# A change to a kernel

A Trainium2 kernel in raw Bass. Each change is traced through the code before it is run; then its result is given, and at the end why.

## The inputs

From the reference program:

~~~python
D_MODEL = 2048
BATCH = 1
SEQ = 256
DEPTH = 2
N_EVEN = (DEPTH + 1) // 2
N_ODD = DEPTH // 2
GLA_HEADS = 4
GLA_DK = 128
GLA_DV = 256
GLA_GATE_RANK = 16
GLA_TAU = 16.0
GLA_CHUNK = 64
DIL_PAIRS = ((128, 1), (512, 4), (2048, 16))
DIL_GROUPS = len(DIL_PAIRS)
DIL_HEADS = 4
DIL_HEAD_DIM = 128
DIL_BLOCK = 128
MLSTM_HEADS = 4
MLSTM_DQK = 128
MLSTM_DV = 256
MLSTM_CONV = 4
MLSTM_CHUNK = 64
MLA_HEADS = 8
MLA_Q_RANK = 512
MLA_KV_RANK = 512
MLA_NOPE = 128
MLA_ROPE = 64
MLA_DV = 128
ROPE_THETA = 10000.0
ATTN_BLOCK = 128
FFN_HIDDEN = -((-8 * D_MODEL) // (3 * 256)) * 256
DEEPNORM_ALPHA = (2.0 * DEPTH) ** 0.25
DEEPNORM_BETA = (8.0 * DEPTH) ** -0.25
GLA_QK_W = GLA_HEADS * GLA_DK
GLA_V_W = GLA_HEADS * GLA_DV
DIL_W = DIL_GROUPS * DIL_HEADS * DIL_HEAD_DIM
EVEN_SPLITS = (GLA_QK_W, GLA_QK_W, GLA_V_W, GLA_GATE_RANK, GLA_V_W, DIL_W, DIL_W, DIL_W)
EVEN_IN = sum(EVEN_SPLITS)
EVEN_OUT = GLA_V_W + DIL_HEADS * DIL_HEAD_DIM
MQK_W = MLSTM_HEADS * MLSTM_DQK
def setup_inputs(seed=0):
    out = dict(first_inputs(seed))
    for name, value in second_inputs(seed + 1).items():
        if name != "x":
            out[name + "_2"] = value
    return out
def setup_inputs(seed=0):
    import zlib
    import numpy as np
    out = dict(_drawn_inputs(seed))
    spreads = {}
    factors = {'even_gla_bg': 6.011,
     'even_gla_norm_g': 8.0,
     'odd_conv_b': 8.0,
     'odd_mlstm_bi': 64.0,
     'odd_mlstm_norm_g': 111.268,
     'odd_mla_qnorm_g': 8.0,
     'odd_mla_kvnorm_g': 8.0,
     'ssm_lam_re_2': 200.0,
     'ssm_lam_im_2': 36.944,
     'ssm_log_dt_2': 42.504,
     'ssm_b_re_2': 51.008,
     'ssm_b_im_2': 51.752,
     'ssm_c_re_2': 50.016,
     'ssm_c_im_2': 51.064,
     'b_glu_2': 2.671,
     'na_rpb_2': 2.883}
    for name, (base, spread) in spreads.items():
        noise = np.random.default_rng([zlib.crc32(name.encode()), seed]).standard_normal(out[name].shape)
        drawn = base * np.exp(spread * noise) if base else spread * noise
        out[name] = __import__('jax').numpy.asarray(drawn.astype(out[name].dtype))
    for name, factor in factors.items():
        out[name] = (out[name] * factor).astype(out[name].dtype)
    return out
~~~

## The kernel

This version passes the check below. Parts that the changes do not touch are left out, as marked.

~~~python
from collections import Counter
from contextlib import ExitStack, contextmanager
import math
import numpy as np
import concourse.bass as bass
from concourse import mybir
F32 = mybir.dt.float32
F32R = mybir.dt.float32r
I32 = mybir.dt.int32
ACT = mybir.ActivationFunctionType
ALU = mybir.AluOpType
AX_X = mybir.AxisListType.X
P = 128
TOK = 256
TT = TOK // P
D = 2048
KT_D = D // P
BLK = 512
# ... lines 19 to 21 left out
CHUNK = 64
# ... lines 23 to 36 left out
class Count:
# ... lines 38 to 40 left out
        self.per = {}
        self.end = 0
        self.base = 0
        self.side = None
# ... lines 45 to 47 left out
    def stage(self, side):
        self.base, self.side = self.n["unit"], side
        self.base_block = self.n["block"] + 4
    def beside(self):
        if self.side is not None:
            self.side(self.n["unit"] - self.base - 1)
    def until(self, unit):
        return self.now("unit", unit - self.n["unit"])
    def freed(self, block):
        v = block // 2 + 1
        return v if self.i is None else v + self.i * (self.per["block"] // 2)
# ... lines 59 to 75 left out
def units_of(kts, cols):
    most = max(1, UNIT // cols)
    n = -(-kts // most)
    size = -(-kts // n)
    return [(k, min(size, kts - k)) for k in range(0, kts, size)]
def build(nc, A, out, upto=99):
    ctx = ExitStack()
    base = -(-nc.sbuf_base // 64) * 64
# ... lines 84 to 93 left out
    SCR = 20480
    aT_hi = at("act_hi", SCR, [P, KT_D, TOK], F32R)
    aT_lo = at("act_lo", SCR + 4096, [P, KT_D, TOK], F32R)
    hT_hi = at("hid_hi", SCR + 8192, [P, 8, TOK], F32R)
    hT_lo = at("hid_lo", SCR + 10240, [P, 8, TOK], F32R)
# ... lines 99 to 104 left out
    def scr(off, shape, dt=F32):
        n_view[0] += 1
        assert off + int(np.prod(shape[1:])) <= 12288
        return at(f"scratch_{n_view[0]}", SCR + off, shape, dt)
# ... lines 109 to 117 left out
    lo_ready = sem("lo_ready")
    w_used = sem("w_used")
    acc_free = [sem("acc_free0"), sem("acc_free1")]
# ... lines 121 to 136 left out
    def unit_load(sp, c, src, cols):
# ... lines 138 to 140 left out
        if u >= RAW_SLOTS:
            sp.wait_ge(lo_ready, c.now("unit", 1 - RAW_SLOTS))
# ... lines 143 to 149 left out
    def unit_hi(act, c, size):
        u = c.n["unit"]
        act.wait_ge(landed[u % RAW_SLOTS], c.now("unit", RAW_SLOTS, RAW_SLOTS, 16))
        if u >= SPLIT_SLOTS:
            act.wait_ge(w_used, c.now("unit", 1 - SPLIT_SLOTS))
        nc.scalar.copy(w_hi[:, u % SPLIT_SLOTS, :size], raw[:, u % RAW_SLOTS, :size]).then_inc(hi_ready, 1)
        c.n["unit"] += 1
    def unit_lo(dve, c, size):
        u = c.n["unit"]
        dve.wait_ge(hi_ready, c.now("unit", 1))
# ... lines 160 to 162 left out
    def block_split(one, eng, c, kts, cols, between=None):
        us = units_of(kts, cols)
        for j, (_, nk) in enumerate(us):
            if between is not None and j == (len(us) + 1) // 2:
                between()
                between = None
            one(eng, c, nk * cols)
            c.beside()
        c.end = c.n["unit"]
        c.n["block"] += 1
        if between is not None:
            between()
    def block_mm(pe, c, kts, cols, hi, lo, k0=0, stands=None):
        b = c.n["block"]
        pair = b % 2
        if b >= 2:
            pe.wait_ge(acc_free[pair], c.freed(b - 2))
        for k, nk in units_of(kts, cols):
            s = c.n["unit"] % SPLIT_SLOTS
            if stands is not None:
                stands(k // 2)
            pe.wait_ge(lo_ready, c.now("unit", 1))
            for j in range(nk):
                wh = w_hi[:, s, j * cols:(j + 1) * cols]
                wl = w_lo[:, s, j * cols:(j + 1) * cols]
                for m in range(TT):
                    ah = hi[:, k0 + k + j, m * P:(m + 1) * P]
                    al = lo[:, k0 + k + j, m * P:(m + 1) * P]
                    o = psum[:, 2 * pair + m, :cols]
                    nc.tensor.matmul(o, ah, wh, start=(k + j == 0), stop=False)
                    nc.tensor.matmul(o, ah, wl, start=False, stop=False)
                    last = nc.tensor.matmul(o, al, wh, start=False, stop=(k + j == kts - 1))
            last.then_inc(w_used, 1)
            c.n["unit"] += 1
            c.beside()
        c.n["block"] += 1
    def evac_at(eng, c, e, block, do):
        eng.wait_ge(w_used, c.base + e + 1)
# ... lines 201 to 203 left out
        last.then_inc(acc_free[pair], 1)
    def narrow_mm(pe, c, cols):
        pair = c.n["block"] % 2
        pe.wait_ge(acc_free[pair], c.freed(c.n["block"] - 2))
        o = psum[:cols, 2 * pair, :TOK]
        for k, nk in units_of(KT_D, cols):
            s = c.n["unit"] % SPLIT_SLOTS
            pe.wait_ge(lo_ready, c.now("unit", 1))
# ... lines 212 to 221 left out
    def evac(eng, c, end, block, dst, do):
        eng.wait_ge(w_used, c.until(end))
# ... lines 224 to 226 left out
        last.then_inc(acc_free[pair], 1)
# ... lines 228 to 238 left out
    def turn_take_hi(act, c, dst):
        act.wait_ge(turned, c.now("turn", 1))
        t = c.n["turn"]
        nc.scalar.copy(dst, psum[:, 4 + t % 2, :]).then_inc(turn_hi, 1)
        c.n["turn"] += 1
        c.n["split_turn"] += 1
    def turn_take_lo(dve, c, dst, hi):
        dve.wait_ge(turn_hi, c.now("split_turn", 1))
        t = c.n["turn"]
        nc.vector.tensor_tensor(dst, psum[:, 4 + t % 2, :], hi.bitcast(F32), ALU.subtract).then_inc(turn_free[t % 2], 1)
        c.n["turn"] += 1
        c.n["split_turn"] += 1
    def gained_hi(act, c, k, gain, hi=aT_hi):
        act.wait_ge(turned, c.now("turn", 1))
        t = c.n["turn"]
        for j in range(2):
            last = nc.scalar.activation(hi[:, k + j, :], psum[:, 4 + t % 2, j * TOK:(j + 1) * TOK], ACT.Copy,
                                        scale=gain[:, j:j + 1])
# ... lines 257 to 259 left out
    def gained_lo(dve, c, k, gain, hi=aT_hi, lo=aT_lo):
        dve.wait_ge(turn_hi, c.now("split_turn", 1))
        t = c.n["turn"]
        for j in range(2):
            last = nc.vector.scalar_tensor_tensor(
                out=lo[:, k + j, :], in0=psum[:, 4 + t % 2, j * TOK:(j + 1) * TOK], scalar=gain[:, j:j + 1],
                in1=hi[:, k + j, :].bitcast(F32), op0=ALU.mult, op1=ALU.subtract)
# ... lines 267 to 281 left out
    def take_act_hi(act, c, hi, kts, k0=0):
        for k in range(0, kts, 2):
            turn_take_hi(act, c, hi[:, k0 + k:k0 + k + 2, :].rearrange("p k t -> p (k t)"))
    def take_act_lo(dve, c, hi, lo, kts, k0=0):
        for k in range(0, kts, 2):
            turn_take_lo(dve, c, lo[:, k0 + k:k0 + k + 2, :].rearrange("p k t -> p (k t)"),
                         hi[:, k0 + k:k0 + k + 2, :].rearrange("p k t -> p (k t)"))
    LEAD = KT_D // 2
    LEAD_EARLY = 2
    def lead_early(one, eng, c):
        for _ in range(LEAD_EARLY):
            one(eng, c, UNIT)
    def lead_split(one, eng, c, take, prepare=None):
        if prepare is not None:
            prepare(0)
            prepare(1)
        for u in range(LEAD):
            if prepare is not None and u in (2, 4):
# ... lines 300 to 304 left out
        c.end = c.n["unit"]
        c.n["block"] += 1
    def lead_hi(act, c, gain=None, also=None):
        def take(k):
            if gain is None:
                turn_take_hi(act, c, aT_hi[:, k, :].rearrange("p k t -> p (k t)"))
            else:
                gained_hi(act, c, k.start, gain[:, k])
            if also is not None:
                also(k.start // 2)
        lead_split(unit_hi, act, c, take)
    def lead_lo(dve, c, prepare, gain=None):
        def take(k):
            if gain is None:
                turn_take_lo(dve, c, aT_lo[:, k, :].rearrange("p k t -> p (k t)"), aT_hi[:, k, :].rearrange("p k t -> p (k t)"))
            else:
                gained_lo(dve, c, k.start, gain[:, k])
        lead_split(unit_lo, dve, c, take, prepare)
    def second_block(c, e):
        first = c.base_block
        if e < 72 - 8:
            return first + (e + 16) // 8
        return first + 10 + (e - 64) // 2
    def second_stage(eng, c, one):
        block_split(one, eng, c, KT_D, BLK)
        block_split(one, eng, c, KT_D, BLK)
        for _ in range(8):
            block_split(one, eng, c, KT_D, BLK)
        for _ in range(17):
            block_split(one, eng, c, 4, BLK)
        c.side = None
    def lead_mm(pe, c, src, stands):
# ... lines 337 to 344 left out
        if b >= 2:
            pe.wait_ge(acc_free[pair], c.freed(b - 2))
        for u in range(LEAD):
# ... lines 348 to 350 left out
            pe.wait_ge(lo_ready, c.now("unit", 1))
            s = c.n["unit"] % SPLIT_SLOTS
            for j in range(2):
                wh, wl = (w[:, s, j * BLK:(j + 1) * BLK] for w in (w_hi, w_lo))
                for m in range(TT):
                    ah, al = (a[:, 2 * u + j, m * P:(m + 1) * P] for a in (aT_hi, aT_lo))
# ... lines 357 to 361 left out
            c.n["unit"] += 1
# ... lines 363 to 385 left out
    ln_vec = [[big(o, [P, D]), big(o + D, [P, D])] for o in (12544, 10784, 10912, 10240)]
# ... lines 387 to 417 left out
    def block_at(c, e):
        return c.base_block + sum(e >= end for end in c.ends)
    def mixer_stage(c, side, ends):
        c.stage(side)
        c.base -= LEAD
        c.base_block = c.n["block"] - 1
        c.ends = ends
    def taken(eng, c, e):
        b = block_at(c, e)
        eng.wait_ge(acc_free[b % 2], c.freed(b))
    def mixer_splits(one, eng, c, blocks):
        for kts, cols in blocks:
            block_split(one, eng, c, kts, cols)
# ... lines 431 to 497 left out
    def latent_item(i):
        h, m = i // 2, i % 2
        q, nk, r = slice(m * P, (m + 1) * P), P * (m + 1), slice(64 * (h % 2), 64 * (h % 2) + 64)
        return {"i": i, "n": 8 + i, "sc": l_sc, "pt": l_pt, "stat": l_stat, "cols": nk,
                "pairs": [(lqT[:, h, q], lkT[:, h, :nk]), (lqrT[r, h // 2, q], lkrT[r, :nk])],
                "add": mla_mask[:, 128:256] if m == 0 else mla_mask[:, :], "scale": 192 ** -0.5,
# ... lines 504 to 515 left out
    vs = [big(13312, [P, TT, BLK]), big(6144, [P, TT, BLK]), mv]
    acc = [big(o, [P, TT, BLK]) for o in (11264, 12288, 13312, 5120)]
    acc_last = big(4096, [P, TT, BLK])
    zeros = big(6144, [P, 256])
    y_ssm = big(14336, [P, TT, BLK])
    t_glu = big(15360, [P, TT, BLK])
# ... lines 522 to 528 stand in the diff
    par = big(19456, [P, 22, GJ])
    bst = big(2048, [P, 2, 6144])[:, :, 0:2048].rearrange("p r (n s e) -> p r n s e", s=T4, e=16)
    braw = big(4096, [P, 2, GJ, 16])
    bbar = big(5120, [P, 2, GJ, 16])
    coef = [big(o, [P, 2, GJ, 16]) for o in (4096, 10240)]
    part_a = big(6144, [P, 2, GJ, 16])
# ... lines 535 to 542 left out
    ux = scr(8192, [NCH, GJ, T4, 16])
    hs = scr(8192, [P, NCH, 2, GJ])
# ... lines 545 to 562 left out
    acc_y = big(4096, [P, TT, D])
    SEC_COLS = [3072, 0, 1024, 2048, 512, 1536, 2560, 3584]
    def sec_item(i):
        g, h, m = i // 8, i % 8 // 2, i % 2
        q = slice(m * P, (m + 1) * P)
        return {"i": i, "n": 24 + i, "sc": n_sc, "pt": n_pt, "stat": n_stat, "cols": TOK,
                "pairs": [(qT[g][:, h, q], kT[g][:, h, :])], "add": bias[:, i % 4, :] if g < 2 else zeros[:], "scale": 1.0,
# ... lines 570 to 594 left out
    def item_act(act, c, it):
        i, n, cols = it["i"], it["n"], it["cols"]
        least, total, _ = item_stat(it)
        def exp():
            act.wait_ge(att_scaled, n + 1)
            of = it["sc"][:, i % 2, :cols]
            nc.scalar.activation(of, of, ACT.Exp, bias=least, scale=-1.0, accum_out=total).then_inc(att_exped, 1)
# ... lines 602 to 606 left out
    def item_dve(dve, c, it):
        i, n, cols = it["i"], it["n"], it["cols"]
        least, total, inv = item_stat(it)
        def scale():
# ... lines 611 to 613 left out
            nc.vector.tensor_tensor_reduce(it["sc"][:, i % 2, :cols], psum[:, 6, 0:cols], it["add"], -it["scale"], 3e38,
# ... lines 615 to 618 left out
            nc.vector.tensor_scalar(it["out"], psum[:, 7, 0:P], inv, None, ALU.mult).then_inc(att_done, 1)
        return scale, finish
    def sec_starts(v):
        return {**{31 + i: i for i in range(8)}, **{54 + i: 8 + i for i in range(8)}, **{68 + i: 16 + i for i in range(8)}}.get(v)
    def ffn(which):
        if which < 2:
# ... lines 625 to 631 stand in the diff
    def fused(E, link, out, in0, scalar, in1, op0, op1, tmp):
        if tmp is None:
            return E.scalar_tensor_tensor(out=out, in0=in0, scalar=scalar, in1=in1, op0=op0, op1=op1)
        link(E.tensor_scalar(tmp, in0, scalar, None, op0))
        return E.tensor_tensor(out, tmp, in1, op1)
    def turns_of(E, link, ang_, whole, turn_, tmp=None):
# ... lines 638 to 648 left out
    def ssm_tables(pool, pc):
# ... lines 650 to 680 left out
        first, second = slice(0, 64), slice(64, 128)
        pool.wait_ge(ready("ssm_b"), 16 * 8)
        src = braw
        for k in range(T4):
            dst = coef[k % 2] if k else bbar
            times(dst, src, 0 if k else 2, 1 if k else 4, (ALU.subtract, ALU.add))
            for ri in range(2):
                G.tensor_copy(bst[first, ri, :, T4 - 1 - k, :], dst[first, ri, :, :])
# ... lines 689 to 694 left out
        for k in range(T4):
            dst = coef[k % 2]
            times(dst, src, 0, 1, (ALU.add, ALU.subtract))
            for ri in range(2):
                G.tensor_copy(cout[first, ri, :, k, :], dst[first, ri, :, :])
# ... lines 700 to 703 left out
    block = ctx.enter_context(nc.Block())
    @block.sync
    def _(sp):
        c = Count()
        def hidden(which):
            w1, w2, n, cols, kts = ffn(which)
            def step(ch, first=False):
                for col in cols(ch):
                    block_load(sp, c, w1, 0, KT_D, col, BLK)
                if not first:
                    for j in range(4):
                        block_load(sp, c, w2, (ch - 1) * kts * P, kts, j * BLK, BLK)
            step(0, True)
            step(1)
            at_ch = 2
            for trips in loops_of(which, n):
                if at_ch > 2:
                    step(at_ch)
                    at_ch += 1
# ... lines 723 to 728 stand in the diff
        for k, nk in units_of(KT_D, BLK):
            if k % 4 == 0:
                for m in range(TT):
                    col = slice(k * P, (k + 4) * P)
                    sp.dma_start(x[:, m, col], A["x"][0, m * P:(m + 1) * P, col]).then_inc(ready(f"x_in{k // 4}"), 16)
# ... lines 734 to 738 left out
        for row, kts in ((0, 8), (1024, 4)):
# ... lines 740 to 758 left out
        if upto >= 5:
            block_load(sp, c, A["w_mem_kv_2"][0], 0, KT_D, 0, BLK)
            block_load(sp, c, A["w_mem_kv_2"][0], 0, KT_D, BLK, BLK)
            def beside_loads(u):
# ... lines 763 to 769 left out
                if i is not None:
# ... lines 771 to 773 left out
            c.stage(beside_loads)
# ... lines 775 to 784 left out
            c.stage(None)
# ... lines 786 to 794 left out
    def _(pool):
# ... lines 796 to 802 left out
        for dst, src in ((wg2[:], A["even_gla_wg2"][0]), (gla_bg[:], A["l_gla_bg"]), (restart[:], A["c_restart"]),
                         (chunk_pred[:], A["c_chunk_pred"]), (dil_mask[:], A["c_dil_mask"])):
# ... lines 805 to 807 left out
        def vectors(n, which, layer):
            name = f"vec{n}"
            spread(ln_vec[n][0][:], A[f"{which}_g"][layer:layer + 1, :]).then_inc(ready(name), 16)
            spread(ln_vec[n][1][:], A[f"{which}_b"][layer:layer + 1, :]).then_inc(ready(name), 16)
# ... lines 812 to 890 left out
    def _(act):
# ... lines 892 to 894 left out
        def blocks_only(n, kts):
            for _ in range(n):
                block_split(unit_hi, act, c, kts, BLK)
        def layer_norm(n):
            if upto > n:
                lead_early(unit_hi, act, c)
# ... lines 901 to 904 left out
        def square_quarter(src, q, away=dump):
            for m in range(TT):
                col = slice(q * BLK, (q + 1) * BLK)
                last = A_(away[:, m, col], src[:, m, col], ACT.Square, accum_out=sumsq[:, 4 * m + q:4 * m + q + 1])
            last.then_inc(ready("squared"), 1)
        def row_rms(k):
            act.wait_ge(ready("square_sum"), k)
            root(rms[:, 0:2], rms[:, 2:4], eps6, 1 / D).then_inc(ready("row_rms"), 1)
# ... lines 913 to 940 left out
        def root(dst, src, eps_, scale=1.0):
            return A_(dst, src, ACT.Sqrt, bias=eps_, scale=scale)
        def squares(src, dst, away=None):
# ... lines 944 to 946 left out
            away = psum[:, 6 + k % 2, :] if away is None else away[:, k % 2, :]
# ... lines 948 to 954 left out
        def odd_act(u):
# ... lines 956 to 972 left out
            if e == 17:
                act.wait_ge(w_used, c.base + 18)
                nc.scalar.copy(tail_T[:], psum[:72, 2 * (b % 2), :TOK]).then_inc(acc_free[b % 2], 1)
            if e == 19:
                tail_turn.append(c.n["turn"])
                act_turn(act, c, lqkv[:, :, 1016:1088])
            if e in (18, 20, 22, 23):
# ... lines 980 to 982 left out
                gained_hi(act, c, k, (qn_g if k < 4 else kvn_g)[:, k % 4:k % 4 + 2], hT_hi)
# ... lines 984 to 1046 left out
            if e == 64:
                act.wait_ge(ready("ml_rows"), 1)
                for n in range(4):
                    ch = slice(n * CHUNK, (n + 1) * CHUNK)
# ... lines 1051 to 1086 left out
        def even_act(u):
# ... lines 1088 to 1095 left out
            if e == 16:
                act.wait_ge(w_used, c.base + 17)
                nc.scalar.copy(g1T[:], psum[:16, 2 * (b % 2), :TOK]).then_inc(acc_free[b % 2], 1)
# ... lines 1099 to 1106 left out
            if e == 21:
                act_link(c, A_(ge[:], ge[:], ACT.Exp, scale=-1.0))
            if e == 22:
                A_(ge[:], ge[:], ACT.Ln, bias=one).then_inc(ready("gla_soft"), 1)
            if e == 25:
                act.wait_ge(ready("gla_b"), 1)
                A_(ge[:], gb[:], ACT.Exp, scale=1 / 16).then_inc(ready("gla_e"), 1)
            if e == 26:
                A_(gla_a[:], gb[:], ACT.Exp, scale=-1 / 16).then_inc(ready("gla_e"), 1)
                A_(gdec[:], gb[:].rearrange("p (n l) -> p n l", l=CHUNK)[:, :, CHUNK - 1], ACT.Exp, scale=1 / 16).then_inc(ready("gla_e"), 1)
            if e == 27:
                act.wait_ge(ready("gla_end"), 1)
                A_(gke[:], gke[:], ACT.Exp, scale=1 / 16).then_inc(ready("gla_e"), 1)
# ... lines 1120 to 1136 left out
            if 62 <= e < 66:
                if e == 62:
                    act.wait_ge(ready("even_small"), 16 * 6)
                gained_hi(act, c, 2 * (e - 62), gla_g, hT_hi)
# ... lines 1141 to 1149 left out
            if 0 <= i < 8 and e % 2 == 0:
                least, total, _ = (d_stat[:, k, i:i + 1] for k in range(3))
                act.wait_ge(att_scaled, i + 1)
                of = d_sc[:, i % 2, 0:384 * (i % 2 + 1)]
                A_(of, of, ACT.Exp, bias=least, scale=-1.0, accum_out=total).then_inc(att_exped, 1)
            if wide_turn(e) is not None:
                i, (t0, _) = wide_turn(e)
                act_turn(act, c, wide_pt(i, t0, 3))
            if e in (128, 133):
                k = 2 * (128, 133).index(e)
                turn_take_hi(act, c, aT_hi[:, k:k + 2, :].rearrange("p k t -> p (k t)"))
        def second_act(u):
            e = u - 4
            t = c.n["turn"]
            b0 = 0 if e < -16 else second_block(c, e)
# ... lines 1165 to 1177 left out
            if e == -16:
# ... lines 1179 to 1181 left out
                root(mem_rs, mem_rs, eps6, 1 / D).then_inc(ready("mem_root"), 1)
# ... lines 1183 to 1189 left out
            if e == -9:
                act.wait_ge(ready("mem_scale"), 1)
                evac_at(act, c, e, b0, lambda m, o: A_(tok_rows[:, m, :], o, ACT.Copy, scale=mem_rs[:, m:m + 1]))
# ... lines 1193 to 1196 left out
            if e == -1:
                evac_at(act, c, e, b0, lambda m, o: A_(mv[:, m, :], o, ACT.Copy, scale=mem_rs[:, m:m + 1]))
            if e == -3:
                act.wait_ge(ready("x_sum"), 1)
                root(x_rs, x_rs, eps6, 1 / D).then_inc(ready("x_root"), 1)
            if e == 7:
                act.wait_ge(ready("x_scale"), 1)
                evac_at(act, c, e, b0, lambda m, o: A_(tok_rows[:, m, :], o, ACT.Copy, scale=x_rs[:, m:m + 1]))
# ... lines 1205 to 1213 left out
            if e in (15, 23, 39, 47, 63):
                scale = x_rs if e in (23, 47) else x_rsq
                if e == 15:
                    act.wait_ge(ready("ssm_ux"), 16 * TT * T4)
                evac_at(act, c, e, b0, lambda m, o: A_(tok_rows[:, m, :], o, ACT.Copy, scale=scale[:, m:m + 1]))
            if e in (31, 55):
                evac_at(act, c, e, b0, lambda m, o: A_(vs[e // 55][:, m, :], o, ACT.Copy, scale=x_rs[:, m:m + 1]))
# ... lines 1221 to 1233 left out
            if i is not None:
                item_act(act, c, sec_item(i))[0]()
            i = sec_starts(e - 2)
            if i is not None:
# ... lines 1238 to 1269 left out
            if e in (65, 67, 69, 71):
                evac_at(act, c, e, b0, lambda m, o: nc.scalar.copy(acc[(e - 65) // 2][:, m, :], o))
# ... lines 1272 to 1274 left out
            if e in (75, 76):
                k = 12 + 2 * (e - 75)
                turn_take_hi(act, c, aT_hi[:, k:k + 2, :].rearrange("p k t -> p (k t)"))
# ... lines 1278 to 1290 left out
            if e in (92, 94, 96, 98):
# ... lines 1292 to 1296 left out
                if q == 3:
                    act.wait_ge(ready("post_sum"), 1)
                    root(post_sum, post_sum, eps6, 1 / D).then_inc(ready("post_root"), 1)
# ... lines 1300 to 1306 left out
        def hidden(which):
            w1, w2, n, cols, kts = ffn(which)
            r, h = ft_r[which // 2], ft_h[which // 2]
            def take_block(end, b, col, before):
                if which < 2:
                    if before is not None:
                        act.wait_ge(acc_free[before % 2], c.freed(before))
                    evac(act, c, end, b, lambda m: r[:, m, :], lambda m, o, s: A_(o, s, ACT.Silu))
                else:
                    if c.n["hidden_h"]:
                        act.wait_ge(ready("hidden_h"), c.now("hidden_h"))
                    evac(act, c, end, b, lambda m: r[:, m, :], lambda m, o, s: A_(o, s, ACT.Relu, scale=mlp_rs[:, m:m + 1]))
                    act.wait_ge(acc_free[b % 2], c.freed(b))
# ... lines 1320 to 1323 left out
            def step(ch, last_second=None, also=None):
                def beside(u):
                    if also is not None:
                        also(u)
                    if 6 <= u < 6 + kts // 2:
                        k = 2 * (u - 6)
                        turn_take_hi(act, c, hT_hi[:, k:k + 2, :].rearrange("p k t -> p (k t)"))
                start = c.n["block"]
                if last_second is None:
                    start -= 1
                else:
                    c.stage(beside)
                    block_split(unit_hi, act, c, KT_D, BLK)
                end0 = c.end
                def mid():
                    take_block(end0, start, 0, last_second)
                block_split(unit_hi, act, c, KT_D, BLK, mid)
                end1 = c.end
                second = (lambda: take_block(end1, start + 1, BLK, None)) if which == 2 else None
                if last_second is None:
                    if second:
                        second()
                else:
                    for j in range(4):
                        block_split(unit_hi, act, c, kts, BLK, second if j == 0 else None)
                    c.stage(None)
            step(0)
            step(1, c.n["block"] - 1, ssm_first if which == 1 else None)
            for n_loop, trips in enumerate(loops_of(which, n)):
                if n_loop:
# ... lines 1354 to 1376 stand in the diff
        mixer_splits(unit_hi, act, c, EVEN_BLOCKS)
        blocks_only(4, 4)
        c.stage(None)
        layer_norm(1)
        if upto >= 2:
            hidden(0)
            layer_norm(2)
        if upto >= 3:
            mixer_stage(c, odd_act, ODD_ENDS)
            mixer_splits(unit_hi, act, c, ODD_BLOCKS)
            blocks_only(4, 8)
            c.stage(None)
# ... lines 1389 to 1391 left out
        if upto >= 5:
            second_stage(act, c, unit_hi)
        if upto >= 6:
            for u in (98, 99):
                unit_hi(act, c, UNIT)
# ... lines 1397 to 1401 left out
            root(mlp_rs, mlp_rs, eps6, 1 / D).then_inc(ready("mlp_root"), 1)
# ... lines 1403 to 1406 left out
    def _(dve):
# ... lines 1408 to 1412 left out
        def add_out(end, b, dst, j, scale=None):
            def do(m, o, s):
                if scale is None:
                    return TENS(o, o, s, ALU.add)
                return STT(out=o, in0=o, scalar=scale, in1=s, op0=ALU.mult, op1=ALU.add)
            return lambda: evac(dve, c, end, b, lambda m: dst[:, m, j * BLK:(j + 1) * BLK], do)
        def with_stats(add, b, j):
            def go():
                add()
                dve.wait_ge(acc_free[b % 2], c.freed(b))
                for m in range(TT):
                    last = V.bn_stats(stats[:, m, :, :].rearrange("p c s -> p (c s)")[:, 6 * j:6 * j + 6],
# ... lines 1425 to 1439 stand in the diff
                last = V.bn_aggr(mean_var[:, m, :], stats[:, m, :, :].rearrange("p c s -> p (c s)"))
            last.then_inc(ready("ln_stats"), 1)
            dve.wait_ge(ready("ln_stats"), n)
        def ln_quarter(n, q):
            g, b = ln_vec[n - 1]
            if q == 0:
# ... lines 1446 to 1472 left out
        def add_normed(k, g, g_ready):
            row_rms(k)
            dve.wait_ge(ready(g_ready), 16)
            for q in range(4):
                col = slice(q * BLK, (q + 1) * BLK)
                for m in range(TT):
                    last = STT(out=acc_y[:, m, col], in0=acc_y[:, m, col], scalar=rms[:, m:m + 1], in1=g[:, col],
                               op0=ALU.mult, op1=ALU.mult)
# ... lines 1481 to 1487 stand in the diff
            c.n["done"] += 1
        def even_dve(u):
            e = u - 4
            b = block_at(c, e)
            if e in (9, 10, 17, 18, 31, 32, 58, 59, 66, 67, 74, 75, 82, 83, 90, 91, 98, 99):
# ... lines 1493 to 1546 left out
            if 62 <= e < 66:
                gained_lo(dve, c, 2 * (e - 62), gla_g, hT_hi, hT_lo)
            if wide_turn(e) is not None:
# ... lines 1550 to 1566 left out
            if e in (128, 133):
                k = 2 * (128, 133).index(e)
                turn_take_lo(dve, c, aT_lo[:, k:k + 2, :].rearrange("p k t -> p (k t)"),
                             aT_hi[:, k:k + 2, :].rearrange("p k t -> p (k t)"))
# ... lines 1571 to 1593 left out
        def odd_dve(u):
# ... lines 1595 to 1610 left out
            if e in (18, 20, 22, 23):
                k = {18: 0, 20: 2, 22: 4, 23: 6}[e]
                gained_lo(dve, c, k, (qn_g if k < 4 else kvn_g)[:, k % 4:k % 4 + 2], hT_hi, hT_lo)
# ... lines 1614 to 1662 left out
            if e in (58, 61, 65, 70):
                k = 2 * (58, 61, 65, 70).index(e)
                turn_take_lo(dve, c, hT_lo[:, k:k + 2, :].rearrange("p k t -> p (k t)"),
                             hT_hi[:, k:k + 2, :].rearrange("p k t -> p (k t)"))
# ... lines 1667 to 1702 left out
            if e in (60, 61):
                for n in (2 * e - 120, 2 * e - 119):
                    ch = slice(n * CHUNK, (n + 1) * CHUNK)
                    last = (n + 1) * CHUNK - 1
                    link(V.tensor_tensor_scan(rows[:, R_M, ch], zrow[:], rows[:, R_A, ch], m_prev[:, n:n + 1], ALU.add, ALU.max))
# ... lines 1708 to 1778 left out
        def second_dve(u):
            e = u - 4
            b0 = 0 if e < -16 else second_block(c, e)
            if -20 <= e < -12:
                gained_lo(dve, c, 2 * (e + 20), g_mem[:, 2 * (e + 20):2 * (e + 20) + 2])
# ... lines 1784 to 1790 stand in the diff
            if e in (-15, -13, -11, -9):
                ln_quarter(4, (e + 15) // 2)
            if e == -14:
                dve.wait_ge(ready("mem_root"), 1)
                V.reciprocal(mem_rs, mem_rs).then_inc(ready("mem_scale"), 1)
# ... lines 1796 to 1829 left out
            if i is not None:
# ... lines 1831 to 1833 left out
            if i is not None:
# ... lines 1835 to 1838 left out
            if i is not None:
# ... lines 1840 to 1853 left out
            if e in (73, 75, 77, 79):
                to = acc[(e - 73) // 2]
                evac_at(dve, c, e, b0, lambda m, o: TENS(to[:, m, :], to[:, m, :], o, ALU.add))
            if e in (75, 76):
                k = 12 + 2 * (e - 75)
                turn_take_lo(dve, c, aT_lo[:, k:k + 2, :].rearrange("p k t -> p (k t)"),
                             aT_hi[:, k:k + 2, :].rearrange("p k t -> p (k t)"))
            if e == 81:
                dve.wait_ge(ready("b_glu_in"), 16)
                evac_at(dve, c, e, b0, lambda m, o: TENS(t_glu[:, m, :], o, b_glu[:], ALU.add))
# ... lines 1864 to 1874 left out
            if e in (83, 85, 87, 89, 91, 93, 95, 97):
                q = (e - 83) // 2 % 4
                to, ratio = acc[q], (mq_ratio if e < 91 else ys_ratio)
                evac_at(dve, c, e, b0, lambda m, o: STT(out=to[:, m, :], in0=o, scalar=ratio[:, m:m + 1], in1=to[:, m, :],
# ... lines 1879 to 1923 left out
        def hidden(which):
            w1, w2, n, cols, kts = ffn(which)
            r, h = ft_r[which // 2], ft_h[which // 2]
            dst = x if which < 2 else acc_y
            tail = slice(3 * BLK, 4 * BLK)
            if which < 2:
# ... lines 1930 to 1932 left out
            else:
                last = V.memset(acc_y[:, :, tail], 0.0)
            link(last)
            def take_second(end, b):
                dve.wait_ge(acc_free[(b - 1) % 2], c.freed(b - 1))
                evac(dve, c, end, b, lambda m: h[:, m, :], lambda m, o, s: TENS(o, r[:, m, :], s, ALU.mult))
            def first_out(end, b, j):
                if which < 2:
# ... lines 1941 to 1948 stand in the diff
                        k = 2 * (u - 6)
                        turn_take_lo(dve, c, hT_lo[:, k:k + 2, :].rearrange("p k t -> p (k t)"),
                                     hT_hi[:, k:k + 2, :].rearrange("p k t -> p (k t)"))
                start = c.n["block"]
                if ch is None:
                    start -= 1
                else:
                    c.stage(beside)
                    block_split(unit_lo, dve, c, KT_D, BLK, before)
                block_split(unit_lo, dve, c, KT_D, BLK)
                end1 = c.end
                if ch is None:
                    return lambda: take_second(end1, start + 1)
                out_ = (lambda: take_second(end1, start + 1)) if which < 2 else None
                for j in range(4):
                    block_split(unit_lo, dve, c, kts, BLK, out_)
                    e, b = c.end, c.n["block"] - 1
                    out_ = first_out(e, b, j) if first_outs and j < 3 else add_out(e, b, dst, j)
                c.stage(None)
                return out_
            after = step(None, None, False)
            after = step(1, after if which < 2 else None, True)
            if which == 1:
                ssm_ratio()
            for n_loop, trips in enumerate(loops_of(which, n)):
                if n_loop:
                    step(2, add_out(c.end, c.n["block"] - 1, dst, 3), False, True)
# ... lines 1976 to 2000 stand in the diff
        mixer_splits(unit_lo, dve, c, EVEN_BLOCKS)
        residual(4, 1, None)
        c.stage(None)
        layer_norm(1)
        if upto >= 2:
            hidden(0)
            layer_norm(2)
        if upto >= 3:
            mixer_stage(c, odd_dve, ODD_ENDS)
            mixer_splits(unit_lo, dve, c, ODD_BLOCKS)
            residual(8, 3, None)
            c.stage(None)
# ... lines 2013 to 2015 left out
        if upto >= 5:
            second_stage(dve, c, unit_lo)
        if upto >= 6:
            for u in (98, 99):
                unit_lo(dve, c, UNIT)
# ... lines 2021 to 2031 left out
    def _(pe):
# ... lines 2033 to 2043 left out
        def block_taken(e):
            b = second_block(c, e)
            pe.wait_ge(acc_free[b % 2], c.freed(b))
        def tiles(src, k):
            turn(pe, c, [src[:, m, (k + j) * P:(k + j + 1) * P] for j in range(2) for m in range(TT)])
        def even_pe(v):
# ... lines 2050 to 2100 left out
            if 62 <= v < 66:
                h = v - 62
                pe.wait_ge(ready("gla_done"), h + 1)
                latent_turns.append(c.n["turn"])
                tiles(g_o, 2 * h)
            if wide_turn(v) is not None:
# ... lines 2107 to 2142 left out
        def odd_pe(v):
# ... lines 2144 to 2170 left out
            if v in (58, 61, 65, 70):
                h = 2 * (58, 61, 65, 70).index(v)
                pe.wait_ge(att_done, 8 + 2 * h + 4)
                latent_turns.append(c.n["turn"])
# ... lines 2175 to 2247 left out
        def second_pe(v):
            if -20 <= v < -12:
# ... lines 2250 to 2252 left out
                lead_turns.append(c.n["turn"])
# ... lines 2254 to 2259 left out
            if -8 <= v < 0:
                k = 2 * (v + 8)
                pe.wait_ge(ready("x_quarter"), 12 + k // 4 + 1)
                lead_turns.append(c.n["turn"])
# ... lines 2264 to 2288 left out
            if i is not None:
# ... lines 2290 to 2293 left out
            if i is not None:
                item_pe(pe, c, sec_item(i))[1]()
            i = sec_starts(v - 3)
            if i is not None:
# ... lines 2298 to 2343 left out
        def hidden(which):
            w1, w2, n, cols, kts = ffn(which)
            h = ft_h[which // 2]
            def hidden_stands(second, times):
                if which < 2:
                    pe.wait_ge(acc_free[second % 2], c.freed(second))
                else:
                    pe.wait_ge(ready("hidden_h"), times)
            def turn_hidden(k):
                turn(pe, c, [h[:, m, (k + j) * P:(k + j + 1) * P] for j in range(2) for m in range(TT)])
            def step(second, times, also=None):
                def beside(u):
                    if also is not None:
                        also(u)
                    if 2 <= u < 2 + kts // 2:
                        if u == 2:
                            hidden_stands(second, times)
                        turn_hidden(2 * (u - 2))
                if second is not None:
                    c.stage(beside)
                    block_mm(pe, c, KT_D, BLK, aT_hi, aT_lo)
                block_mm(pe, c, KT_D, BLK, aT_hi, aT_lo)
                if second is not None:
                    pe.wait_ge(turn_free[0], c.now("turn", 1, 2))
                    pe.wait_ge(turn_free[1], c.now("turn", 0, 2))
                    for _ in range(4):
                        block_mm(pe, c, kts, BLK, hT_hi, hT_lo)
                    c.stage(None)
            step(None, 0)
            step(c.n["block"] - 1, 2)
            for n_loop, trips in enumerate(loops_of(which, n)):
                if n_loop:
# ... lines 2376 to 2390 stand in the diff
        lead_mm(pe, c, of_x, lambda q: pe.wait_ge(ready(f"x_in{q}"), 16 * TT))
        mixer_stage(c, even_pe, EVEN_ENDS)
        block_mm(pe, c, KT_D, BLK, aT_hi, aT_lo)
        narrow_mm(pe, c, 16)
        for _ in range(13):
            block_mm(pe, c, KT_D, BLK, aT_hi, aT_lo)
# ... lines 2397 to 2399 left out
        for _ in range(4):
            block_mm(pe, c, 8, BLK, hT_hi, hT_lo)
        all_turned()
        c.stage(None)
        for _ in range(4):
            block_mm(pe, c, 4, BLK, aT_hi, aT_lo)
# ... lines 2406 to 2408 left out
        if upto >= 3:
            lead_mm(pe, c, of_x, lambda q: pe.wait_ge(ready("x_quarter"), 4 + q + 1))
            mixer_stage(c, odd_pe, ODD_ENDS)
            block_mm(pe, c, KT_D, BLK, aT_hi, aT_lo)
            narrow_mm(pe, c, 72)
            block_mm(pe, c, KT_D, BLK, aT_hi, aT_lo)
            all_turned()
            for k0, n in ((0, 3), (4, 4)):
                for _ in range(n):
                    block_mm(pe, c, 4, BLK, hT_hi, hT_lo, k0)
            for _ in range(5):
                block_mm(pe, c, KT_D, BLK, aT_hi, aT_lo)
            for t in latent_turns:
                turn_stands(pe, t)
            for _ in range(4):
                block_mm(pe, c, 8, BLK, hT_hi, hT_lo)
            all_turned()
            c.stage(None)
            for _ in range(4):
                block_mm(pe, c, 8, BLK, aT_hi, aT_lo)
# ... lines 2429 to 2431 left out
        if upto >= 5:
            block_mm(pe, c, KT_D, BLK, aT_hi, aT_lo, 0, batch_stands)
            block_mm(pe, c, KT_D, BLK, aT_hi, aT_lo)
            block_mm(pe, c, KT_D, BLK, aT_hi, aT_lo, 0, lambda u: batch_stands(8 + u))
            for _ in range(7):
                block_mm(pe, c, KT_D, BLK, aT_hi, aT_lo)
            for k0, n in ((0, 4), (4, 4), (12, 1), (8, 4), (0, 4)):
                all_turned()
                for _ in range(n):
                    block_mm(pe, c, 4, BLK, aT_hi, aT_lo, k0)
            c.stage(None)
# ... lines 2443 to 2446 left out
def program(nc, shapes, dtypes, upto=99):
    aps = {n[3:]: nc.dram_tensor(n, shapes[n], dtypes[n], kind="ExternalInput").ap() for n in shapes}
    out = nc.dram_tensor("out_x", (1, TOK, D), F32, kind="ExternalOutput").ap()
    build(nc, aps, out, upto)
def tables():
# ... lines 2452 to 2458 left out
    for m in range(TT):
        q = np.arange(P)[:, None] + m * P
        k = np.arange(P * (m + 1))[None, :]
        for window, dilation in ((128, 1), (512, 4), (2048, 16)):
            ok = (k <= q) & ((q - k) % dilation == 0) & (q - k <= window)
            parts.append(np.where(ok, 0.0, NEG).astype(f))
# ... lines 2465 to 2521 left out
~~~

## The check

Each version is built for the chip and then run in the instruction-level simulator with its race detector on. The run must end, and the outputs must be finite and agree with the reference within bounds. A version can fail by a data race, a semaphore race, a deadlock, NaN or inf, wrong values, a read of memory that it has not written, or a refusal by the build. The simulator fills memory that was never written with NaN and refuses most reads of bytes that still belong to an earlier tile. The race detector takes semaphore waits and drains, with what follows from them, as order. Queue order serves between TensorE's matmuls and transposes, except in the row-tile case below; on another engine it does not order a compute instruction's write after an earlier compute instruction's read, whatever the distance. It also counts as data races, when nothing orders them, two engines on one PSUM bank and 32-partition quadrant, reads included; two matmuls from different row tiles of one tiling mode into one bank and quadrant; and two Pool instructions in which different Q7 cores both read or both write the same 16 partitions, the cores being counted from each operand's start partition. A wait on an engine's compute instruction covers its earlier compute instructions. Most reads of SBUF or PSUM bytes last written under another tensor's name are refused, padding included.

## Change 1, to the kernel above

~~~diff
--- before.py
+++ after.py
@@ -522,7 +522,7 @@
     mix_post = big(16384, [P, D])
     b_glu = big(18432, [P, 512])
     mlp_post = big(2048, [P, D])
-    dump = scr(0, [P, TT, D])
+    dump = scr(8192, [P, TT, D])
     GJ = 32
     T4 = 4
     NCH = TOK // T4
@@ -625,7 +625,12 @@
             return A["ffn_wgu"][which], A["ffn_wd"][which], HID // 512, lambda ch: (ch * 512, ch * 512 + HID), 4
         return A["w_ff1_2"][0], A["w_ff2_2"][0], FF // 1024, lambda ch: (ch * 1024, ch * 1024 + 512), 8
     def loops_of(which, n):
-        return (5, n - 8) if which == 1 else (n - 2,)
+        return (5, n - 9) if which == 1 else (n - 3,)
+    def last_turn(u, kts, first):
+        k = 2 * (u - first)
+        return k if 0 <= k < kts else None
+    def last_hidden(which):
+        return (hT_hi[:, 4:8, :], hT_lo[:, 4:8, :]) if which < 2 else (aT_hi, aT_lo)
     def ffn_body(kts):
         n = 16 + 4 * len(units_of(kts, 512))
         return {"unit": n, "block": 6, "turn": kts // 2, "split_turn": kts // 2, "hidden_h": 2 if kts == 8 else 0}
@@ -723,6 +728,7 @@
                 with c.loop(sp, trips, {"unit": ffn_body(kts)["unit"]}) as i:
                     step(i + at_ch)
                 at_ch += trips
+            step(n - 1)
             for j in range(4):
                 block_load(sp, c, w2, (n - 1) * kts * P, kts, j * BLK, BLK)
         w = A["even_w_in"][0]
@@ -1354,23 +1360,30 @@
                     step(7, c.n["block"] - 5, ssm_turns)
                 with c.loop(act, trips, ffn_body(kts)) as i:
                     step(i, c.n["block"] - 5)
-            take_act_hi(act, c, hT_hi, kts)
+            def last_turns(u):
+                k = last_turn(u, kts, 20 + kts // 2)
+                if k is not None:
+                    turn_take_hi(act, c, last_hidden(which)[0][:, k:k + 2, :].rearrange("p k t -> p (k t)"))
+            step(n - 1, c.n["block"] - 5, last_turns)
             if which < 2:
                 if which == 1:
                     c.stage(second_act)
                     c.base += 24
                 blocks_only(4, kts)
                 return
-            between = None
-            for j in range(4):
-                block_split(unit_hi, act, c, kts, BLK, between)
-                between = squares_of_out(c.n["block"] - 1, j)
-            between()
+            first = c.n["block"]
+            def beside(u):
+                if u in (8, 12):
+                    j = u // 4 - 2
+                    squares_of_out(first + j, j)
+            c.stage(beside)
+            blocks_only(4, kts)
+            c.stage(None)
+            for j in (2, 3):
+                squares_of_out(first + j, j)
         def squares_of_out(b, j):
-            def go():
-                act.wait_ge(acc_free[b % 2], c.freed(b))
-                square_quarter(acc_y, j)
-            return go
+            act.wait_ge(acc_free[b % 2], c.freed(b))
+            square_quarter(acc_y, j)
         lead_early(unit_hi, act, c)
         lead_hi(act, c)
         mixer_stage(c, even_act, EVEN_ENDS)
@@ -1425,15 +1438,27 @@
                                       x[:, m, j * BLK:(j + 1) * BLK])
                 last.then_inc(ready("ln_cols"), 1)
             return go
+        def outs_beside(kts, out_of, before=None):
+            side, u0, b0 = c.side, c.n["unit"], c.n["block"]
+            per = len(units_of(kts, BLK))
+            outs = [(-1, before)] if before is not None else []
+            outs += [(per * (j + 1) - 1, out_of(u0 + per * (j + 1), b0 + j, j)) for j in range(4)]
+            def also(u):
+                e = u + c.base - u0 - 4
+                while outs and outs[0][0] <= e:
+                    outs.pop(0)[1]()
+                if side is not None:
+                    side(u)
+            c.side = also
+            return outs
         def residual(kts, n, scale=ALPHA):
-            out_ = None
+            outs = outs_beside(kts, lambda end, b, j: with_stats(add_out(end, b, x, j, scale), b, j))
             for j in range(4):
-                block_split(unit_lo, dve, c, kts, BLK, out_)
-                b = c.n["block"] - 1
-                out_ = with_stats(add_out(c.end, b, x, j, scale), b, j)
+                block_split(unit_lo, dve, c, kts, BLK)
             if upto > n:
                 lead_early(unit_lo, dve, c)
-            out_()
+            for _, out_ in outs:
+                out_()
         def ln_aggregate(n):
             dve.wait_ge(ready("ln_cols"), 4 * n)
             for m in range(TT):
@@ -1481,7 +1506,6 @@
                 link(last)
                 TENS(x[:, :, col], x[:, :, col], acc_y[:, :, col], ALU.add).then_inc(ready("x_quarter"), 1)
         pr = lambda k: par[:, k, :]
-        held = []
         def done(name):
             k = 88 + c.n["done"] % 8
             V.tensor_copy(smalls[:, k:k + 1], ident[:, 0:1]).then_inc(ready(name), 1)
@@ -1784,7 +1808,6 @@
                 if e == -13:
                     done("mem_turned")
             if e == -17:
-                held[0]()
                 ln_aggregate(4)
                 dve.wait_ge(ready("mem_squared"), 1)
                 V.reduce_sum(mem_rs, mem_sq.rearrange("p (m q) -> p m q", q=4), AX_X).then_inc(ready("mem_sum"), 1)
@@ -1941,8 +1964,10 @@
                     return add_out(end, b, x, j, ALPHA)
                 return lambda: evac(dve, c, end, b, lambda m: dst[:, m, j * BLK:(j + 1) * BLK],
                                     lambda m, o, s: V.tensor_copy(o, s))
-            def step(ch, before, first_outs, passed=False):
+            def step(ch, before, first_outs, passed=False, also=None):
                 def beside(u):
+                    if also is not None:
+                        also(u)
                     if passed and 4 <= u < 20:
                         c.n["turn"] += 1
                     if 6 <= u < 6 + kts // 2:
@@ -1976,25 +2001,29 @@
                 end, b = c.end, c.n["block"] - 1
                 with c.loop(dve, trips, ffn_body(kts) | {"dve_step": 0}):
                     step(2, add_out(end, b, dst, 3), False)
-            end, b = c.end, c.n["block"] - 1
-            add_out(end, b, dst, 3)()
-            take_act_lo(dve, c, hT_hi, hT_lo, kts)
-            out_ = None
+            def last_turns(u):
+                k = last_turn(u, kts, 20 + kts // 2)
+                if k is not None:
+                    hi, lo = last_hidden(which)
+                    turn_take_lo(dve, c, lo[:, k:k + 2, :].rearrange("p k t -> p (k t)"),
+                                 hi[:, k:k + 2, :].rearrange("p k t -> p (k t)"))
+            before = step(2, add_out(c.end, c.n["block"] - 1, dst, 3), False, False, last_turns)
             if which == 1:
                 c.stage(second_dve)
                 c.base += 24
+            def out_of(end, b, j):
+                out_ = add_out(end, b, dst, j)
+                return with_stats(out_, b, j) if which < 2 else out_
+            outs = outs_beside(kts, out_of, before)
             for j in range(4):
-                block_split(unit_lo, dve, c, kts, BLK, out_)
-                b = c.n["block"] - 1
-                out_ = add_out(c.end, b, dst, j)
-                if which < 2:
-                    out_ = with_stats(out_, b, j)
+                block_split(unit_lo, dve, c, kts, BLK)
             if which == 1:
-                held.append(out_)
                 return
+            c.side = None
             if which < 2 and upto > 2 * which + 2:
                 lead_early(unit_lo, dve, c)
-            out_()
+            for _, out_ in outs:
+                out_()
         lead_early(unit_lo, dve, c)
         lead_lo(dve, c, None)
         mixer_stage(c, even_dve, EVEN_ENDS)
@@ -2376,15 +2405,20 @@
                     step(c.n["block"] - 5, 0, ssm_turns)
                 with c.loop(pe, trips, ffn_body(kts)) as i:
                     step(c.n["block"] - 5, 4 + 2 * i)
-            hidden_stands(c.n["block"] - 5, 2 * n)
-            for k in range(0, kts, 2):
-                turn_hidden(k)
+            up = c.n["block"] + 1
+            def last_turns(u):
+                k = last_turn(u, kts, 16 + kts // 2)
+                if k is not None:
+                    if k == 0:
+                        hidden_stands(up, 2 * n)
+                    turn_hidden(k)
+            step(c.n["block"] - 5, 2 * n - 2, last_turns)
             wait_turns(pe, c)
             if which == 1:
                 c.stage(second_pe)
                 c.base += 24
             for _ in range(4):
-                block_mm(pe, c, kts, BLK, hT_hi, hT_lo)
+                block_mm(pe, c, kts, BLK, *last_hidden(which))
         def of_x(m, k):
             return x[:, m, k * P:(k + 1) * P]
         pe.wait_ge(ready("ident"), 16)
~~~

### Trace

1. The hunks in order.
 - `dump` moves from `scr(0)` to `scr(8192)`.
 - `loops_of` runs one trip fewer. `last_turn` and `last_hidden` are new: `hT[4:8]` for `which < 2`, `aT_hi/aT_lo` for the MLP.
 - Sync adds `step(n - 1)` after the loops.
 - Act unrolls the last step with `last_turns`. The MLP squares move to a side function at u = 8 and 12, then after the blocks.
 - DVE gains `outs_beside`. `residual` and the tail of `hidden` drain `acc` through it.
 - `held` goes, with its call at e == -17.
 - The DVE `step` takes `also`, and the last step is unrolled.
 - PE unrolls the last step, turns the last hidden chunk inside it, and feeds the last four blocks from `last_hidden`.

2. Chunk counts. HID = 5632, so n = 11 for the first two FFNs. For `which == 0`: chunks 0, 1, eight trips (2..9), then 10. For `which == 1`: 0, 1, five trips (2..6), 7, two trips (8, 9), then 10. Sync's `step(n - 1)` loads w1 of chunk 10 and w2 of chunk 9, followed by the existing w2 loads of chunk 10. All engines handle 16 + 4·2 = 24 units in that step. The MLP has kts = 8, hence 32 units. Each trip removed is matched by one unrolled step, so counts agree.

3. Is the last chunk turned after it exists? Let B be the block count before the last step; `up = c.n["block"] + 1` is B+1, the step's second hidden block. With kts = 4, PE's `last_turn(u, 4, 18)` gives k = 0 at u = 18 and 2 at u = 19. DVE runs `take_second` as `between` of the first output block, after unit 16, and its increment on `acc_free` follows the write of h. PE waits `c.freed(up)` at u = 18, which is that increment. For the MLP, PE turns at u = 20..23 after `hidden_h >= 2 * n`. Each chunk adds 2 by `ffn_body`, and the loop wait `4 + 2 * i` stands for chunk 1 + i, so `2 * n - 2` and `2 * n` stand for chunks n-2 and n-1. Act takes the second block between units 17 and 18. The h bytes are ready.

4. Can the turns block? Banks alternate over `4 + t % 2`. With kts = 4, Act and DVE take at u = 22 and 23. With kts = 8 they take at 24..27, while PE turns at 20..23. PE's third turn, after unit 22, needs the take after unit 24. The existing hidden turns have the same distance: PE at 2..5, takes at 6..9, third turn at 4 needing the take at 6. No new depth of weight slots is required. `wait_turns` before the last blocks follows takes that belong to units PE has already consumed.

5. Does a take overwrite an operand in use? For `which < 2`, the step's output matmuls read hT[0:4], and the last chunk lands in hT[4:8], so they are disjoint. For the MLP, aT[0:8] is overwritten by takes that wait on `turned`. PE increments that at u ≥ 20, after the matmuls of u = 0..15 that read aT. The Trainium skill's PSUM and TensorE pages say matmuls complete in program order, so those reads are covered. DVE follows through `turn_hi`. All eight k tiles (0, 2, 4, 6, two each) are written before `block_mm(..., *last_hidden(which))` reads k = 0..7. For kts = 4 the slice has four tiles, all written.

6. Does something else live in hT[4:8], scratch 9216..10239 and 11264..12287, during FFN 1? The printed overlays there, apart from `dump` (step 7), are `ux` and `hs`. `ux` holds SSM input; Act waits for its DMAs at e == 15 of the second stage, after PE's last FFN block. Pool's visible tables lie in `big`. Lines 535-542 and 545-562 are left out, so other scratch views cannot be ruled out, but no printed line conflicts.

7. `dump`: 8192 + 2·2048 = 12288 meets the assert exactly. It now covers hT_hi and hT_lo, and leaves aT free for the MLP's last operands. Could Act write it while PE reads hT? The first MLP square waits `acc_free` for block `first`, which DVE increments after `w_used` of that block. PE's reads of hT in the previous step's blocks came earlier. DVE's hT_lo writes precede the same increment. Nothing reads `dump`. Other default-`dump` calls, if any, are in left-out lines.

8. Drain timing in `outs_beside`: `e = u + c.base - u0 - 4`, and u + base is n - 1, so e is the local unit index minus 4. With kts = 4, `before` fires after local unit 3, F0 after 5, F1 after 7, F2 after 9, F3 after 11. PE's F1 begins at unit 2 and needs `before`; DVE reaches unit 3 with PE through unit 1, needing two split slots. F2 begins at 4 and needs F0, freed after 5; F3 begins at 6 and needs F1, freed after 7. Again two slots each. The printed second-stage drains at e = 65, 67, 69 have the same lag of four units with two-unit blocks. No wait cycle arises.

9. With kts = 8, the entries fire after local units 3, 7, 11, 15, and the last after the blocks. F1 starts at 4, F2 at 8, F3 at 12, so each bank pair is freed just before or as needed. For FFN 0, F2 and F3 remain after eight units. They are drained after `lead_early`, since `outs` is the same list that pops shortened. No block is drained twice or skipped.

10. `which == 1`: `outs_beside` keeps `second_dve` as `side`. The stage base is 24 ahead, so local unit 11 is u = -13, e = -17. F3's entry pops before `side(u)`, hence before `ln_aggregate(4)`, which is where `held[0]()` stood. PE turns memory at v = -20, local unit 4; the takes begin at local unit 8, after the F0 and F1 drains. PE's third memory turn at unit 6 needs the unit-8 take. DVE's F2 drain at 9 waits `w_used` through unit 5, already reached. This closes.

11. `residual` in the even mixer: the last four blocks start at stage unit 137. The preceding block ends at 136 and its side drain falls at u = 140, local 3, before F0 at local 5. Argument `scale=None` only adds, so x columns keep their sums. The lambda receives `end`, `b`, `j` as values, so there is no late binding.

12. MLP squares: u = 8 waits F0 (DVE after unit 7), u = 12 waits F1 (after 11), and 2 and 3 follow the blocks. `acc_free` is awaited after DVE's add to that acc_y column, including `before` for column 3. The data is final.

13. Weighing: no fault is found on the printed lines. The riskiest new access is the MLP's take into `aT_hi/aT_lo` inside the step that also reads them, closed by `act.wait_ge(turned, c.now("turn", 1))` behind PE's u ≥ 20 turns. The residual doubt is a hidden scratch view in hT[4:8] or an unseen use of `dump`. The forecast is a pass.

Verdict before the run: it passes the check (chance of passing: 80 in 100).

### Result

The version passed the check. It also gave the right result on a Trainium2 chip.

## Why change 1 passed

A near version failed with a data race:

~~~text
RaceCondition: Single-core race (core 0)
READ(act_hi_53) without proper synchronization with prior op WRITE(scratch_114_172) which is Activation instruction #1902, but this READ is only synchronized with Activation instructions through #1901.
Prior Instruction I-6864 : ACT Activation wait:S[acc_free1]>=126 out=[dt.float32@scratch_114_172_set:[[4096, 128], [1, 512]], dt.float32@smalls_58_set+16:[[128, 128], [1, 1]]] in=[dt.float32@big_138_196_set:[[4096, 128], [1, 512]], 0, 1, 0] func=ActivationFunctionType.Square 
[cut]
~~~

From that version to this one:

~~~diff
--- before.py
+++ after.py
@@ -523,5 +523,5 @@
     b_glu = big(18432, [P, 512])
     mlp_post = big(2048, [P, D])
-    dump = scr(0, [P, TT, D])
+    dump = scr(8192, [P, TT, D])
     GJ = 32
     T4 = 4
~~~

The MLP's last four blocks now read `aT_hi, aT_lo`, through `block_mm(pe, c, kts, BLK, *last_hidden(which))`. During those blocks Act squares finished columns: `squares_of_out` waits on `acc_free` and writes its throwaway result to `dump`. That wait covers PE only through the drained block. PE still reads the same hidden tiles for the later column blocks.

`dump = scr(8192, [P, TT, D])` keeps this safe. It spans scratch words 8192 to 12287, exactly `hT_hi` and `hT_lo`. PE last reads those in the preceding step's output blocks, before the `w_used` that DVE's drain waits for.

The near version had `scr(0)`, words 0 to 4095, exactly `aT_hi`. Its message names an Activation `Square` writing `scratch_114_172` after `S[acc_free1]>=126`, and a read of `act_hi_53` ordered only through Activation #1901 when the write is #1902. The output offset 0 with 512 elements fits the first square, m = 0 of column 0, over k tiles 0 and 1. The reader is likely a matmul of a later output block; the message does not name its instruction.

In the kernel before the change, `scr(0)` was safe there because the last blocks read `hT_hi, hT_lo`. The rule, from the check and the message, is that a write and a read of the same bytes on two engines need a wait between them.

The trace in hindsight. Step 7 decided it: it placed `dump` over hT, noted that this leaves aT free for the MLP's last operands, and closed the write against PE's earlier hT reads through `acc_free`. Step 13 ranked the takes into aT as riskiest, while the near version broke at `dump`. Steps 6 and 7 left other scratch views and other `dump` users open; step 8 needed two split slots although `SPLIT_SLOTS` is not printed; step 11 rested on the left-out even drains. The passing run settles these for the simulator's race, deadlock and value checks. The correct chip result is separate evidence for that run.

To carry over. When a change moves a matmul's operands to another buffer, check every throwaway output that aliases that buffer. A wait that frees one PSUM block does not cover later blocks that read the same operands again.
